# A change to a kernel

A Trainium2 kernel in Tile for eight cores. Each change is traced through the code before it is run; then its result is given, and at the end why.

## The inputs

From the reference program:

~~~python
D_MODEL = 1024
BATCH = 1
SEQ = 2048
DEPTH = 1
CHUNK = 64
Q_BLOCK = 128
EPS = 1e-6
SB_HEADS = 8
SB_HEAD_DIM = 64
SB_WIDTH = SB_HEADS * SB_HEAD_DIM
MLA_HEADS = 8
MLA_NOPE_DIM = 64
MLA_ROPE_DIM = 32
MLA_V_DIM = 64
MLA_Q_LORA = 384
MLA_KV_LORA = 256
MLA_QK_DIM = MLA_NOPE_DIM + MLA_ROPE_DIM
MLA_WIDTH = MLA_HEADS * MLA_V_DIM
ROPE_THETA = 10000.0
N_BRANCH = 2
IN_SPLIT_SIZES = (SB_WIDTH, SB_WIDTH, SB_WIDTH, SB_WIDTH,
                  MLA_Q_LORA, MLA_KV_LORA, MLA_ROPE_DIM, MLA_WIDTH,
                  N_BRANCH * D_MODEL)
IN_COLS = sum(IN_SPLIT_SIZES)
kernel_name = "hybrid_stickbreaking_mla_gated_block"
_drawn_inputs = setup_float32
def setup_float32(seed: int = 0) -> dict:
    key = jax.random.key(0)
    ks = jax.random.split(key, 16)
    f32 = jnp.float32
    def nrm(k, shape, fan_in):
        return jax.random.normal(k, shape, f32) * (fan_in ** -0.5)
    def gain(k, n):
        return 1.0 + 0.01 * jax.random.normal(k, (DEPTH, n), f32)
    return {
        "x": jax.random.normal(ks[0], (BATCH, SEQ, D_MODEL), f32),
        "norm_in_g": gain(ks[1], D_MODEL),
        "w_in": nrm(ks[2], (DEPTH, D_MODEL, IN_COLS), D_MODEL),
        "b_gate": 0.1 * jax.random.normal(ks[3], (DEPTH, N_BRANCH * D_MODEL), f32),
        "q_norm_g": gain(ks[4], MLA_Q_LORA),
        "w_q_up": nrm(ks[5], (DEPTH, MLA_Q_LORA, MLA_HEADS * MLA_QK_DIM), MLA_Q_LORA),
        "kv_norm_g": gain(ks[6], MLA_KV_LORA),
        "w_kv_up": nrm(ks[7], (DEPTH, MLA_KV_LORA, MLA_HEADS * (MLA_NOPE_DIM + MLA_V_DIM)), MLA_KV_LORA),
        "w_o_sb": nrm(ks[8], (DEPTH, SB_WIDTH, D_MODEL), SB_WIDTH),
        "w_o_mla": nrm(ks[9], (DEPTH, MLA_WIDTH, D_MODEL), MLA_WIDTH),
        "w_out": nrm(ks[10], (DEPTH, D_MODEL, D_MODEL), D_MODEL),
        "norm_f_g": 1.0 + 0.01 * jax.random.normal(ks[11], (D_MODEL,), f32),
    }
def setup_float32(seed=0):
    import zlib
    import numpy as np
    out = dict(_drawn_inputs(seed))
    spreads = {}
    factors = {'norm_in_g': 8.0, 'b_gate': 7.292, 'q_norm_g': 8.0, 'kv_norm_g': 8.0, 'norm_f_g': 5.653}
    for name, (base, spread) in spreads.items():
        noise = np.random.default_rng([zlib.crc32(name.encode()), seed]).standard_normal(out[name].shape)
        drawn = base * np.exp(spread * noise) if base else spread * noise
        out[name] = __import__('jax').numpy.asarray(drawn.astype(out[name].dtype))
    for name, factor in factors.items():
        out[name] = (out[name] * factor).astype(out[name].dtype)
    return out
def setup_inputs():
    return {k: jnp.asarray(v).astype(jnp.bfloat16) for k, v in setup_float32(0).items()}
~~~

## The kernel

This version passes the check below.

~~~python
import numpy as np
import ml_dtypes
import concourse.bass as bass
from concourse import mybir
F32 = mybir.dt.float32
BF = mybir.dt.bfloat16
HF = mybir.dt.float16
ALU = mybir.AluOpType
AF = mybir.ActivationFunctionType
AX = mybir.AxisListType
GROUPS = [list(range(8))]
EPS = 1e-6
NEG = -1.0e30
def input_shard_spec():
    return {}
def _rope_table():
    half = 16
    inv = (10000.0 ** (-np.arange(half, dtype=np.float32) / half)).astype(np.float32)
    out = np.zeros((8, 128, 2, 256), np.float32)
    for r in range(8):
        pos = np.concatenate([t * 1024 + r * 128 + np.arange(128) for t in range(2)]).astype(np.float32)
        ang = inv[:, None] * pos[None, :]
        c, s = np.cos(ang), np.sin(ang)
        for hh in range(4):
            b = hh * 32
            out[r, b:b + 16, 0] = c
            out[r, b + 16:b + 32, 0] = c
            out[r, b:b + 16, 1] = -s
            out[r, b + 16:b + 32, 1] = s
    return out
def _consts():
    c = np.zeros((128, 1344), np.float32)
    c[:, 0:128] = np.eye(128)
    a = np.arange(128)[:, None]
    b = np.arange(128)[None, :]
    c[:, 128:256] = NEG
    c[:, 256:384] = np.where(a < b, 0.0, NEG)
    c[0:64, 384:448] = NEG
    c[64:128, 448:512] = NEG
    c[:, 512:640] = np.where(a >= b, -1.0, 0.0)
    c[:, 640:768] = -1.0
    c[:, 960:1088] = np.eye(128, k=1) - np.eye(128)
    c[127, 1088] = 1.0
    c[127, 1216:1344] = 1.0
    c[:, 768:896] = NEG
    c[64:128, 896:960] = NEG
    return c.astype(ml_dtypes.bfloat16)
def kernel(tc, ins, outs):
    nc = tc.nc
    out = outs[0]
    x = ins["x"]
    w_in = ins["w_in"]
    pid = nc.sync.partition_id()
    ET = mybir.EngineType
    def a2a(pairs):
        outs_ = [o for o, _, _ in pairs]
        with tc.collective(replica_groups=GROUPS, shared_outs=outs_, sems=len(pairs)) as cc:
            incs = []
            for (o, i, kind), s in zip(pairs, cc.sems):
                if kind == "a2a":
                    incs.append(cc.remote_dma_broadcast_einops(o, i, remote_sem=s, rearrange="R p S f -> S p R f"))
                else:
                    incs.append(cc.remote_dma_broadcast_einops(o, i, remote_sem=s, repeat="R p f -> S p R f"))
            for (o, i, kind), s, n in zip(pairs, cc.sems, incs):
                cc.wait_inc(s, n, acquire=[o])
    def after(ins_, dep):
        tc.add_manual_dep(ins_.ins, dep.ins.name, mybir.DependencyInfo(mybir.DependencyClass.Sync, mybir.DependencyReason.DATA), reason="queue order of the loads")
    ps = tc.psum_pool(name="ps", bufs=1)
    P = tc.sbuf_pool(name="pers", bufs=1)
    man = tc.manual_schedule(engines={ET.PE, ET.Activation, ET.DVE, ET.SP})
    with ps as ps, P as P, man:
        def zt(name="z"):
            return ps.tile([128, 1024], F32, name=name, tag="z", bufs=3)
        def split(z, a):
            return z[:].rearrange("p (a b) -> p a b", a=a)
        cst = P.tile([128, 1344], BF, name="cst")
        ident = cst[:, 0:128]
        tri1 = cst[:, 256:384]
        tri2 = cst[:, 128:384]
        mask_m1 = cst[:, 384:448]
        mask_m2 = cst[:, 448:512]
        negU = cst[:, 512:640]
        negI = cst[:, 640:768]
        shd = cst[:, 960:1088]
        sh0 = cst[:, 1088:1216]
        last = cst[:, 1216:1344]
        identh = P.tile([128, 128], HF, name="identh")
        zeros = P.tile([128, 1], F32, name="zeros")
        nhalf = P.tile([128, 1], F32, name="nhalf")
        x_sb = P.tile([128, 2, 1024], BF, name="x_sb")
        xT = P.tile([128, 8, 256], HF, name="xT")
        vecT = P.tile([128, 32], F32, name="vecT")
        gfb = P.tile([128, 1024], BF, name="gfb")
        rQK = P.tile([128, 8, 256], HF, name="rQK")
        rKQ = P.tile([128, 8, 256], HF, name="rKQ")
        rV = P.tile([128, 8, 128], HF, name="rV")
        dV = P.tile([128, 16, 64], HF, name="dV")
        rM = P.tile([97, 8, 512], HF, name="rM")
        rVm = P.tile([128, 8, 128], BF, name="rVm")
        vaug = P.tile([128, 16, 65], BF, name="vaug")
        gsig = P.tile([128, 16, 256], HF, name="gsig")
        silug = P.tile([128, 8, 256], HF, name="silug")
        wgr = P.tile([128, 8, 8, 2, 64], BF, name="wgr")
        wgl = [P.tile([128, 8, 1024], BF, name=f"wgl{i}", tag=f"wgl{i}", bufs=1) for i in range(2)]
        cd = nc.inline_tensor(_consts(), name="cst_tab")
        rd = nc.inline_tensor(_rope_table(), name="rope_tab")
        win_v = w_in[0].rearrange("(k p) c -> p k c", p=128)
        nc.vector.memset(zeros[:], 0.0)
        nc.vector.memset(nhalf[:], -0.5)
        nc.gpsimd.memset(rM[96:97, :, 256:512], 1.0)
        nc.gpsimd.memset(vaug[:, :, 64:65], 2.0)
        with tc.sbuf_pool(name="ph1", bufs=1) as S:
            wqk = S.tile([128, 8, 1024], BF, name="wqk")
            wv = S.tile([128, 8, 512], BF, name="wv")
            wg = S.tile([128, 8, 1024], BF, name="wg")
            wc = S.tile([128, 8, 672], BF, name="wc")
            wqu = S.tile([128, 3, 768], BF, name="wqu")
            wkvu = S.tile([128, 2, 1024], BF, name="wkvu")
            rope = S.tile([128, 2, 256], F32, name="rope")
            vec = S.tile([32, 128], BF, name="vec")
            st = S.tile([128, 8], F32, name="st")
            for t in range(2):
                nc.sync.dma_start(out=x_sb[:, t, :], in_=x[0, bass.ds(t * 1024 + pid * 128, 128), :])
            nc.scalar.dma_start(out=cst[:], in_=cd[:, :])
            nc.scalar.dma_start(out=vec[0:8, :], in_=ins["norm_in_g"][0].rearrange("(a b) -> a b", b=128))
            nc.scalar.dma_start(out=vec[8:24, :], in_=ins["b_gate"][0].rearrange("(a b) -> a b", b=128))
            nc.scalar.dma_start(out=vec[24:27, :], in_=ins["q_norm_g"][0].rearrange("(a b) -> a b", b=128))
            nc.scalar.dma_start(out=vec[27:29, :], in_=ins["kv_norm_g"][0].rearrange("(a b) -> a b", b=128))
            nc.scalar.activation(st[:, 7:8], nhalf[:], AF.Abs_reciprocal_sqrt)
            for i in range(2):
                nc.sync.dma_start(out=wqk[:, :, i * 512:(i + 1) * 512], in_=win_v[:, :, i * 512:(i + 1) * 512])
            nc.sync.dma_start(out=wc[:], in_=win_v[:, :, 2048:2720])
            nc.sync.dma_start(out=wv[:], in_=win_v[:, :, 1024:1536])
            nc.sync.dma_start(out=wqu[:], in_=ins["w_q_up"][0].rearrange("(k p) c -> p k c", p=128))
            nc.sync.dma_start(out=wkvu[:], in_=ins["w_kv_up"][0].rearrange("(k p) c -> p k c", p=128))
            nc.sync.dma_start(out=rope[:], in_=rd[bass.ds(pid, 1), :, :, :].rearrange("o p a b -> (o p) a b"))
            nc.vector.tensor_copy(identh[:], ident)
            vp = ps.tile([128, 2048], BF, name="vp", tag="z", bufs=3)
            nc.tensor.transpose(vp[:, 0:29], vec[0:29, :], cst[0:29, 0:29])
            nc.vector.tensor_copy(vecT[:, 0:29], vp[:, 0:29])
            gsc = S.tile([128, 5], F32, name="gsc")
            nc.vector.tensor_scalar_mul(gsc[:, 0:3], vecT[:, 24:27], float(np.sqrt(384.0 / 96.0)))
            nc.vector.tensor_scalar_mul(gsc[:, 3:5], vecT[:, 27:29], 16.0)
            ones = S.tile([128, 128], BF, name="ones")
            nc.vector.memset(ones[:], 1.0)
            sqj = S.tile([128, 2, 1024], BF, name="sqj")
            dg = S.tile([128, 2, 128], HF, name="dg")
            nc.scalar.activation(sqj[:, 0], x_sb[:, 0, :], AF.Square, accum_out=st[:, 0:1])
            nc.vector.scalar_tensor_tensor(sqj[:, 1], x_sb[:, 1, :], 1.0, x_sb[:, 1, :], ALU.mult, ALU.mult, accum_out=st[:, 1:2])
            hps = []
            for t in range(2):
                nc.vector.tensor_scalar(st[:, 2 + t:3 + t], st[:, t:t + 1], 1.0 / 1024, EPS, ALU.mult, ALU.add)
                nc.scalar.activation(st[:, 2 + t:3 + t], st[:, 2 + t:3 + t], AF.Abs_reciprocal_sqrt)
                nc.vector.tensor_scalar(dg[:, t, :], identh[:], st[:, 2 + t:3 + t], None, ALU.mult)
                hp = zt("hp")
                hps.append(hp)
                for k in range(8):
                    nc.tensor.matmul(hp[:, k * 128:(k + 1) * 128], x_sb[:, t, k * 128:(k + 1) * 128], dg[:, t, :], start=True, stop=True)
            nc.vector.tensor_tensor(xT[:, :, 0:128], split(hps[0], 8), vecT[:, 0:8].unsqueeze(2).to_broadcast([128, 8, 128]), ALU.mult)
            for k in range(8):
                nc.scalar.activation(xT[:, k, 128:256], hps[1][:, k * 128:(k + 1) * 128], AF.Copy, scale=vecT[:, k:k + 1])
            def heads(z, dst, cols, scale=None):
                zz = split(z, 4)
                dv = dst[:, :, cols].rearrange("p (a e) f -> p a e f", e=2)
                if scale is None:
                    nc.scalar.copy(dv[:, :, 0, :], zz[0:64])
                    return nc.vector.tensor_copy(dv[:, :, 1, :], zz[64:128])
                nc.scalar.mul(dv[:, :, 0, :], zz[0:64], scale)
                return nc.vector.tensor_scalar_mul(dv[:, :, 1, :], zz[64:128], scale)
            sQK = S.tile([128, 8, 256], HF, name="sQK")
            for i in range(2):
                z = zt()
                for e in range(4):
                    c0 = (i * 4 + e) * 128
                    for k in range(8):
                        nc.tensor.matmul(z[:, e * 256:(e + 1) * 256], wqk[:, k, c0:c0 + 128], xT[:, k, :], start=(k == 0), stop=(k == 7))
                qk_done = heads(z, sQK[i * 64:(i + 1) * 64], slice(0, 256), 0.125 if i == 0 else None)
            a2a([(rQK[:], sQK[:], "a2a"), (rKQ[0:64], sQK[64:128], "a2a"), (rKQ[64:128], sQK[0:64], "a2a")])
            for i in range(2):
                d = nc.sync.dma_start(out=wg[:, :, i * 512:(i + 1) * 512], in_=win_v[:, :, (1536, 2720)[i]:(2048, 3232)[i]])
                after(d, qk_done)
            wkr = S.tile([128, 8, 64], BF, name="wkr")
            nc.gpsimd.tensor_copy(wkr[:, :, 0:32], wc[:, :, 640:672])
            nc.gpsimd.tensor_copy(wkr[:, :, 32:48], wc[:, :, 656:672])
            nc.gpsimd.tensor_copy(wkr[:, :, 48:64], wc[:, :, 640:656])
            wqr = S.tile([128, 3, 2, 8, 32], BF, name="wqr")
            wqu_v = wqu[:].rearrange("p k (h e) -> p k h e", e=96)
            wqn = S.tile([128, 3, 8, 64], BF, name="wqn")
            wkn = S.tile([128, 2, 8, 64], BF, name="wkn")
            wkv_v = wkvu[:].rearrange("p k (h e) -> p k h e", e=128)
            for j in range(3):
                nc.gpsimd.tensor_copy(wqn[:, j], wqu_v[:, j, :, 0:64])
            for j in range(2):
                nc.gpsimd.tensor_copy(wkn[:, j], wkv_v[:, j, :, 0:64])
            for j in range(3):
                nc.gpsimd.tensor_copy(wqr[:, j, 0, :, :], wqu_v[:, j, :, 64:96])
                nc.gpsimd.tensor_copy(wqr[:, j, 1, :, 0:16], wqu_v[:, j, :, 80:96])
                nc.gpsimd.tensor_copy(wqr[:, j, 1, :, 16:32], wqu_v[:, j, :, 64:80])
            latA, latB = zt("latA"), zt("latB")
            dsts = [latA[:, 0:256], latA[:, 256:512], latA[:, 512:768], latB[:, 0:256], latB[:, 256:512], latA[0:64, 768:1024]]
            sq = S.tile([128, 5, 256], BF, name="sq")
            for j in (0, 1, 2, 5, 3, 4):
                for k in range(8):
                    lw = wkr[:, k, :] if j == 5 else wc[:, k, j * 128:(j + 1) * 128]
                    nc.tensor.matmul(dsts[j], lw, xT[:, k, :], start=(k == 0), stop=(k == 7))
                if j == 2:
                    nc.scalar.activation(sq[:, 0:3, :], latA[:, 0:768].rearrange("p (a b) -> p a b", a=3), AF.Square)
            nc.scalar.activation(sq[:, 3:5, :], latB[:, 0:512].rearrange("p (a b) -> p a b", a=2), AF.Square)
            sM = S.tile([96, 8, 512], HF, name="sM")
            kt1 = S.tile([32, 256], F32, name="kt1")
            kt2 = S.tile([32, 256], F32, name="kt2")
            nc.vector.tensor_tensor(kt1[:], latA[0:32, 768:1024], rope[0:32, 0, :], ALU.mult)
            nc.vector.tensor_tensor(kt2[:], latA[32:64, 768:1024], rope[32:64, 1, :], ALU.mult)
            nc.vector.tensor_tensor(kt1[:], kt1[:], kt2[:], ALU.add)
            sV = S.tile([128, 8, 2, 64], HF, name="sV")
            zv = zt("zv")
            for t in range(2):
                for k in range(8):
                    nc.tensor.matmul(zv[:, t * 512:(t + 1) * 512], xT[:, k, t * 128:(t + 1) * 128], wv[:, k, :], start=(k == 0), stop=(k == 7))
                if t == 0:
                    for b, js in ((0, (0, 1, 2)), (1, (3, 4))):
                        for i, j in enumerate(js):
                            nc.tensor.matmul(latB[:, 512 + b * 256:768 + b * 256], ones[:], sq[:, j, :], start=(i == 0), stop=(i == len(js) - 1))
            cn = S.tile([128, 5, 256], HF, name="cn")
            inv = S.tile([128, 2, 256], F32, name="inv")
            nc.vector.tensor_scalar(inv[:, 0, :], latB[:, 512:768], 384.0 * EPS, None, ALU.add)
            nc.vector.tensor_scalar(inv[:, 1, :], latB[:, 768:1024], 256.0 * EPS, None, ALU.add)
            nc.scalar.activation(inv[:], inv[:], AF.Abs_reciprocal_sqrt)
            for j in range(5):
                nc.vector.scalar_tensor_tensor(cn[:, j, :], dsts[j], gsc[:, j:j + 1], inv[:, 0 if j < 3 else 1, :], ALU.mult, ALU.mult)
            v_done = nc.scalar.copy(sV[:].rearrange("p s t f -> p t s f"), zv[:].rearrange("p (t a b) -> p t a b", t=2, a=8))
            a2a([(rV[:], sV[:].rearrange("p s t f -> p s (t f)"), "a2a")])
            d = nc.sync.dma_start(out=wgl[0][:], in_=win_v[:, :, 3232:4256])
            after(d, v_done)
            nc.vector.tensor_copy(sM[64:96, :, 256:512], kt1[:].unsqueeze(1).to_broadcast([32, 8, 256]))
            z = zt()
            for e in range(4):
                for j in range(3):
                    nc.tensor.matmul(z[:, e * 256:(e + 1) * 256], wqn[:, j, e * 2:e * 2 + 2, :], cn[:, j, :], start=(j == 0), stop=(j == 2))
            heads(z, sM[0:64], slice(0, 256))
            z = zt()
            for e in range(4):
                for j in range(2):
                    nc.tensor.matmul(z[:, e * 256:(e + 1) * 256], wkn[:, j, e * 2:e * 2 + 2, :], cn[:, 3 + j, :], start=(j == 0), stop=(j == 1))
            heads(z, sM[0:64], slice(256, 512))
            z = zt()
            for v in range(2):
                for q4 in range(2):
                    for j in range(3):
                        o = (v * 2 + q4) * 256
                        nc.tensor.matmul(z[:, o:o + 256], wqr[:, j, v, q4 * 4:q4 * 4 + 4, :], cn[:, j, :], start=(j == 0), stop=(j == 2))
            r1 = S.tile([128, 2, 256], F32, name="r1")
            r2 = S.tile([128, 2, 256], F32, name="r2")
            zz = split(z, 4)
            nc.vector.tensor_tensor(r1[:], zz[:, 0:2], rope[:, 0, :].unsqueeze(1).to_broadcast([128, 2, 256]), ALU.mult)
            nc.vector.tensor_tensor(r2[:], zz[:, 2:4], rope[:, 1, :].unsqueeze(1).to_broadcast([128, 2, 256]), ALU.mult)
            for i in range(4):
                nc.vector.tensor_tensor(sM[64:96, :, 0:256].rearrange("p (q i) f -> p i q f", i=4)[:, i], r1[i * 32:(i + 1) * 32], r2[i * 32:(i + 1) * 32], ALU.add)
            sVm = S.tile([128, 8, 2, 64], BF, name="sVm")
            z = zt()
            for t in range(2):
                for j in range(2):
                    nc.tensor.matmul(z[:, t * 512:(t + 1) * 512], cn[:, 3 + j, t * 128:(t + 1) * 128], wkv_v[:, j, :, 64:128], start=(j == 0), stop=(j == 1))
            m_done = nc.scalar.copy(sVm[:].rearrange("p s t f -> p t s f"), z[:].rearrange("p (t a b) -> p t a b", t=2, a=8))
            a2a([(rM[0:96], sM[:], "a2a"), (rVm[:], sVm[:].rearrange("p s t f -> p s (t f)"), "a2a")])
            d = nc.sync.dma_start(out=wgl[1][:], in_=win_v[:, :, 4256:5280])
            after(d, m_done)
            for k in range(8):
                nc.gpsimd.tensor_copy(wgr[:, k].rearrange("p h b d -> p b h d"), wg[:, k, :].rearrange("p (b h d) -> p b h d", b=2, h=8))
            nc.gpsimd.tensor_copy(vaug[:, :, 0:64].rearrange("p (r t) f -> p r t f", t=2), rVm[:].rearrange("p r (t f) -> p r t f", t=2))
        with tc.sbuf_pool(name="ph2", bufs=1, reuse_waits="tile") as S:
            wo = S.tile([128, 8, 1024], BF, name="wo")
            for i in range(2):
                d = nc.sync.dma_start(out=wo[i * 64:i * 64 + 64, :, :], in_=ins[("w_o_sb", "w_o_mla")[i]][0].rearrange("(h p) c -> p h c", p=64))
                after(d, m_done)
            nc.sync.dma_start(out=gfb[:], in_=ins["norm_f_g"].rearrange("(o d) -> o d", o=1).to_broadcast([128, 1024]))
            osend = [S.tile([128, 8, 128], BF, name=f"os{t}") for t in range(2)]
            orecv = [S.tile([128, 8, 128], BF, name=f"or{t}") for t in range(2)]
            L = {Q: S.tile([128, 4 * Q + 4, 512], HF, name=f"L{Q}", tag=f"L{Q}", bufs=1) for Q in range(4)}
            def gate(i):
                z = zt("zg")
                for e in range(4):
                    for k in range(8):
                        lw = wgr[:, k, (i - 4) * 4 + e, :, :] if i >= 4 else wgl[i // 2][:, k, ((i % 2) * 4 + e) * 128:((i % 2) * 4 + e + 1) * 128]
                        nc.tensor.matmul(z[:, e * 256:(e + 1) * 256], lw, xT[:, k, :], start=(k == 0), stop=(k == 7))
                    yield
                if i >= 4:
                    nc.vector.tensor_copy(silug[:, (i - 4) * 4:(i - 3) * 4, :], split(z, 4))
                else:
                    nc.vector.tensor_tensor(gsig[:, i * 4:i * 4 + 4, :], split(z, 4), vecT[:, 8 + i * 4:12 + i * 4].unsqueeze(2).to_broadcast([128, 4, 256]), ALU.add)
                yield
            def gate_tanh(i):
                if i >= 4:
                    sl = silug[:, (i - 4) * 4:(i - 3) * 4, :]
                    th = S.tile([128, 4, 256], HF, name="th", tag="th", bufs=1)
                    nc.scalar.activation(th[:], sl, AF.Tanh, scale=0.5)
                    nc.vector.scalar_tensor_tensor(sl, th[:], 1.0, sl, ALU.add, ALU.mult)
                else:
                    sl = gsig[:, i * 4:i * 4 + 4, :]
                    nc.scalar.activation(sl, sl, AF.Tanh, scale=0.5)
            def qcols(tile, lo, hi, Q, c0):
                t, R0 = Q // 2, (Q % 2) * 4
                return tile[lo:hi, R0 + c0 // 128:R0 + 4, t * 128:(t + 1) * 128]
            def masks(z, Q, pr, c0):
                if pr >= 2 * Q:
                    nc.tensor.matmul(z[:, c0:c0 + 128], ident, tri1, start=False, stop=False)
                    nc.tensor.matmul(z[:, 512 + c0:768 + c0], ident, tri2, start=False, stop=False)
            def soft(Q, pr):
                c0 = 256 if pr == 2 * Q + 1 else 0
                diag = pr >= 2 * Q
                z = zt("zs")
                for i, (kk, qq, lo) in enumerate(((rKQ, rQK, 0), (rQK, rKQ, 64))):
                    kt = 2 * pr + i
                    nc.tensor.matmul(z[:, i * 512 + c0:(i + 1) * 512], kk[lo:lo + 64, kt % 8, (kt // 8) * 128:(kt // 8 + 1) * 128], qcols(qq, lo, lo + 64, Q, c0), start=True, stop=not diag)
                if diag:
                    nc.tensor.matmul(z[:, c0:c0 + 128], ident, tri1, start=False, stop=True)
                    nc.tensor.matmul(z[:, 512 + c0:768 + c0], ident, tri2, start=False, stop=True)
                nc.scalar.activation(L[Q][:, 2 * pr:2 * pr + 2, c0:512], split(z, 2)[:, :, c0:512], AF.Softplus)
            carry = {}
            def sums(Q, kt):
                Lq, nk = L[Q], 4 * Q + 4
                if kt == nk - 1:
                    carry[Q, kt] = None
                elif kt == nk - 2:
                    carry[Q, kt] = (Lq[:, nk - 1, 256:512], 256)
                else:
                    s = S.tile([128, 512], HF, name="s", tag="s", bufs=14)
                    if kt == nk - 3:
                        nc.gpsimd.memset(s[:, 0:256], 0.0)
                        nc.vector.tensor_tensor(s[:, 256:512], Lq[:, nk - 1, 256:512], Lq[:, nk - 2, 256:512], ALU.add)
                    else:
                        nc.vector.tensor_tensor(s[:], carry[Q, kt + 1][0], Lq[:, kt + 1, :], ALU.add)
                    carry[Q, kt] = (s[:], 0)
            pvs, pvm = {}, {}
            def diffv():
                z = zt("zd")
                for t in range(2):
                    zz = z[:, t * 512:(t + 1) * 512]
                    nc.tensor.matmul(zz, shd, rV[:, :, t * 64:(t + 1) * 64], start=True, stop=False)
                    nc.tensor.matmul(zz[:, 64:512], sh0, rV[:, 0:7, t * 64:(t + 1) * 64], start=False, stop=t == 0)
                    if t == 1:
                        nc.tensor.matmul(zz[:, 0:64], sh0, rV[:, 7, 0:64], start=False, stop=True)
                nc.vector.tensor_copy(dV[:], split(z, 16))
            def sb_z(Q, pr):
                c0 = 256 if pr == 2 * Q + 1 else 0
                z = zt("zb")
                for i in (1, 0):
                    kt = 2 * pr + i
                    b = i * 512
                    ca = carry[Q, kt]
                    nc.tensor.matmul(z[:, b + c0:b + 512], negU, L[Q][:, kt, c0:512], start=True, stop=ca is None)
                    if ca is not None:
                        nc.tensor.matmul(z[:, b + ca[1]:b + 512], negI, ca[0], start=False, stop=True)
                w = S.tile([128, 2, 512], HF, name="w", tag="w", bufs=3)
                nc.scalar.activation(w[:, :, c0:512], split(z, 2)[:, :, c0:512], AF.Exp)
                return w
            def sb_pv(Q, pr, w):
                if Q not in pvs:
                    pvs[Q] = ps.tile([128, 4, 64], F32, name="pvs", tag="pvs", bufs=1)
                for i in (1, 0):
                    kt = 2 * pr + i
                    for j in range(max(0, kt - 4 * Q), 4):
                        nc.tensor.matmul(pvs[Q][:, j, :], w[:, i, j * 128:(j + 1) * 128], dV[:, kt, :], start=(kt == 4 * Q + 3 and j == 3), stop=False)
                        if kt == 0:
                            jt = 4 * Q + j
                            nc.tensor.matmul(pvs[Q][:, j, :], last, rV[:, jt % 8, (jt // 8) * 64:(jt // 8 + 1) * 64], start=False, stop=(j == 3))
            def mla_z(Q, pr):
                c0 = 256 if pr == 2 * Q + 1 else 0
                diag = pr >= 2 * Q
                z = zt("zm")
                for i in range(2):
                    kt = 2 * pr + i
                    b = i * 512
                    t2 = kt // 8
                    nc.tensor.matmul(z[:, b + c0:b + 512], rM[:, kt % 8, 256 + t2 * 128:256 + (t2 + 1) * 128], qcols(rM, 0, 97, Q, c0), start=True, stop=not diag)
                    if diag:
                        o = b + c0
                        m = cst[:, 768:960] if i else mask_m2
                        nc.tensor.matmul(z[:, o:o + 64 + 128 * i], ident, m, start=False, stop=True)
                p = S.tile([128, 2, 512], BF, name="p", tag="p", bufs=3)
                nc.scalar.activation(p[:, :, c0:512], split(z, 2)[:, :, c0:512], AF.Exp)
                return p
            def mla_pv(Q, pr, p):
                if Q not in pvm:
                    pvm[Q] = ps.tile([128, 4, 65], F32, name="pvm", tag="pvm", bufs=1)
                for i in range(2):
                    kt = 2 * pr + i
                    for j in range(max(0, kt - 4 * Q), 4):
                        nc.tensor.matmul(pvm[Q][:, j, :], p[:, i, j * 128:(j + 1) * 128], vaug[:, (kt % 8) * 2 + kt // 8, :], start=(kt == 0 and j == 0), stop=(kt == 4 * Q + 3))
            def mla_max(Q):
                t, R0 = Q // 2, (Q % 2) * 4
                mc = S.tile([128, 4, 2], F32, name="mc", tag="mc", bufs=2)
                nc2 = Q // 2 + 1
                for j in range(4):
                    nk = 4 * Q + j + 1
                    for c in range(nc2):
                        n = min(8, nk - c * 8)
                        last = c == nc2 - 1
                        z = zt("zx")
                        for hh in range((n + 3) // 4):
                            m = min(4, n - hh * 4)
                            fin = last and hh == (n + 3) // 4 - 1
                            nc.tensor.matmul(z[:, hh * 512:hh * 512 + m * 128], rM[0:96, R0 + j, t * 128:(t + 1) * 128], rM[0:96, hh * 4:hh * 4 + m, 256 + c * 128:256 + (c + 1) * 128], start=True, stop=not fin)
                            if fin:
                                nc.tensor.matmul(z[:, n * 128 - 64:n * 128], ident, mask_m1, start=False, stop=True)
                        nc.vector.tensor_reduce(mc[:, j, c:c + 1], z[:, 0:n * 128], AX.X, ALU.max)
                        yield
                mb = S.tile([128, 4], HF, name="mb", tag="mb", bufs=2)
                nc.vector.tensor_reduce(mb[:], mc[:, :, 0:nc2], AX.X, ALU.max)
                yield
                mt = zt("mt")
                for j in range(4):
                    nc.tensor.matmul(mt[0:1, j * 128:(j + 1) * 128], mb[:, j:j + 1], ident, start=True, stop=True)
                nc.vector.tensor_scalar_mul(rM[96:97, R0:R0 + 4, t * 128:(t + 1) * 128], mt[0:1, 0:512].rearrange("p (a b) -> p a b", a=4), -1.0)
                yield
            def finish_quad(Q):
                t, R0 = Q // 2, (Q % 2) * 4
                ob = S.tile([128, 4, 128], BF, name="ob", tag="ob", bufs=2)
                rec = S.tile([128, 4, 1], F32, name="rec", tag="rec", bufs=2)
                nc.vector.reciprocal(rec[:], pvm[Q][:, :, 64:65])
                nc.vector.tensor_scalar_mul(ob[:, :, 0:64], pvs[Q][:], 0.5)
                nc.vector.tensor_tensor(ob[:, :, 64:128], pvm[Q][:, :, 0:64], rec[:].to_broadcast([128, 4, 64]), ALU.mult)
                yield
                tr = ps.tile([128, 2048], BF, name="tr", tag="z", bufs=3)
                for j in range(4):
                    nc.tensor.transpose(tr[:, j * 128:(j + 1) * 128], ob[:, j, :], ident)
                nc.vector.tensor_copy(osend[t][:, R0:R0 + 4, :], tr[:, 0:512].rearrange("p (a b) -> p a b", a=4))
                if Q in (2, 0):
                    a2a([(orecv[t][:], osend[t][:], "a2a")])
                yield
            def final(t):
                og = S.tile([128, 8, 128], BF, name="og", tag="og", bufs=1)
                nc.vector.tensor_tensor(og[:], orecv[t][:], silug[:, :, t * 128:(t + 1) * 128], ALU.mult)
                mT = S.tile([128, 8, 128], BF, name="mT", tag="mT", bufs=1)
                for half in range(2):
                    y = zt("y")
                    for c4 in range(4):
                        ct = half * 4 + c4
                        for hh in range(8):
                            for lo in (0, 64):
                                nc.tensor.matmul(y[:, lo * 8 + c4 * 128:lo * 8 + (c4 + 1) * 128], wo[lo:lo + 64, hh, ct * 128:(ct + 1) * 128], og[lo:lo + 64, hh, :], start=(hh == 0), stop=(hh == 7))
                        if c4 % 2 == 1:
                            yield
                    t1 = S.tile([128, 4, 128], BF, name="t1", tag="t1", bufs=2)
                    t2 = S.tile([128, 4, 128], BF, name="t2", tag="t2", bufs=2)
                    y8 = split(y, 8)
                    nc.vector.scalar_tensor_tensor(t1[:], gsig[:, half * 4:half * 4 + 4, t * 128:(t + 1) * 128], 1.0, y8[:, 0:4], ALU.add, ALU.mult)
                    nc.vector.scalar_tensor_tensor(t2[:], gsig[:, 8 + half * 4:12 + half * 4, t * 128:(t + 1) * 128], 1.0, y8[:, 4:8], ALU.add, ALU.mult)
                    nc.vector.tensor_tensor(mT[:, half * 4:half * 4 + 4, :], t1[:], t2[:], ALU.add)
                yield
                r = S.tile([128, 1024], F32, name="r", tag="r", bufs=1)
                st = S.tile([128, 4], F32, name="st2", tag="st2", bufs=2)
                j2 = S.tile([128, 1024], BF, name="j2", tag="j2", bufs=1)
                z = zt("zo")
                for half in range(2):
                    for ct in range(8):
                        nc.tensor.matmul(z[:, half * 512:(half + 1) * 512], mT[:, ct, :], wout[:, ct, half * 512:(half + 1) * 512], start=(ct == 0), stop=(ct == 7))
                    hs = slice(half * 512, (half + 1) * 512)
                    nc.vector.scalar_tensor_tensor(r[:, hs], z[:, hs], 0.5, x_sb[:, t, hs], ALU.mult, ALU.add)
                    nc.scalar.activation(j2[:, hs], r[:, hs], AF.Square, accum_out=st[:, half:half + 1])
                    yield
                nc.vector.tensor_tensor(st[:, 2:3], st[:, 0:1], st[:, 1:2], ALU.add)
                nc.vector.tensor_scalar(st[:, 2:3], st[:, 2:3], 1.0 / 1024, EPS, ALU.mult, ALU.add)
                nc.gpsimd.tensor_tensor(st[:, 3:4], st[:, 2:3], nhalf[:], ALU.pow)
                of = S.tile([128, 2, 512], BF, name="of", tag="of", bufs=1)
                ev = S.tile([128, 2, 8, 512], BF, name="ev", tag="L3", bufs=1)
                for half in range(2):
                    hs = slice(half * 512, (half + 1) * 512)
                    nc.vector.scalar_tensor_tensor(of[:, half], r[:, hs], st[:, 3:4], gfb[:, hs], ALU.mult, ALU.mult)
                a2a([(ev[:, 0], of[:, 0], "ag"), (ev[:, 1], of[:, 1], "ag")])
                ov = out[0, t * 1024:(t + 1) * 1024, :].rearrange("(r p) (h d) -> p h r d", p=128, h=2)
                for half in range(2):
                    nc.sync.dma_start(out=ov[:, half], in_=ev[:, half])
                yield
            def step(g, n=1):
                for _ in range(n):
                    next(g, None)
            def drain(g):
                for _ in g:
                    pass
            def chain(*gs):
                for g in gs:
                    yield from g
            order = [(Q, kt) for Q in (3, 2, 1, 0) for kt in range(4 * Q + 3, -1, -1)]
            done = [0]
            def more(n, lim):
                for _ in range(n):
                    if done[0] < min(lim, len(order)):
                        sums(*order[done[0]])
                        done[0] += 1
            fill = chain(gate(0), mla_max(3), gate(1), gate(2))
            for Q in (3, 2, 1, 0):
                for pr in range(2 * Q + 1, -1, -1):
                    soft(Q, pr)
                    if Q == 3:
                        more(2, 16)
                    if (Q, pr) == (3, 0):
                        diffv()
                    step(fill, 1)
            drain(fill)
            wout = P.tile([128, 8, 1024], BF, name="wout", tag="wgl0", bufs=1)
            nc.sync.dma_start(out=wout[:], in_=ins["w_out"][0].rearrange("(k p) c -> p k c", p=128))
            fills = {3: (mla_max(2), gate(4)), 2: (mla_max(1), gate(5)), 1: (mla_max(0), gate(3)), 0: (final(1),)}
            tanhs = {3: (), 2: (0, 1, 2, 4), 1: (5,), 0: (3,)}
            pend = None
            for Q in (3, 2, 1, 0):
                fill = chain(*([pend] if pend else []), *fills[Q])
                n = 2 * Q + 2
                pw = pp = None
                for i in range(n):
                    pr = n - 1 - i
                    w = sb_z(Q, pr)
                    if pp is not None:
                        mla_pv(Q, i - 1, pp)
                    step(fill)
                    pp = mla_z(Q, i)
                    if i < len(tanhs[Q]):
                        gate_tanh(tanhs[Q][i])
                    sb_pv(Q, pr, w)
                    more(2, 40)
                    step(fill)
                mla_pv(Q, n - 1, pp)
                if Q != 0:
                    drain(fill)
                pend = finish_quad(Q)
                step(pend)
            step(pend)
            drain(fill)
            drain(final(0))
~~~

## The check

Each version is built for the chip and then run in the instruction-level simulator with its race detector on. The run must end, and the outputs must be finite and agree with the reference within bounds. A version can fail by a data race, a semaphore race, a deadlock, NaN or inf, wrong values, a read of memory that it has not written, or a refusal by the build. The simulator fills memory that was never written with NaN and refuses most reads of bytes that still belong to an earlier tile. Tile gives a tile its slot at its first write; tiles of one tag take their slots in the order in which the code first writes them, while other ready work may be reordered; a deadlock over slots is found when the kernel is built.

## Change 1, to the kernel above

~~~diff
--- before.py
+++ after.py
@@ -67,7 +67,7 @@
         tc.add_manual_dep(ins_.ins, dep.ins.name, mybir.DependencyInfo(mybir.DependencyClass.Sync, mybir.DependencyReason.DATA), reason="queue order of the loads")
     ps = tc.psum_pool(name="ps", bufs=1)
     P = tc.sbuf_pool(name="pers", bufs=1)
-    man = tc.manual_schedule(engines={ET.PE, ET.Activation, ET.DVE, ET.SP})
+    man = tc.manual_schedule(engines={ET.PE, ET.Activation, ET.DVE, ET.SP, ET.Pool})
     with ps as ps, P as P, man:
         def zt(name="z"):
             return ps.tile([128, 1024], F32, name=name, tag="z", bufs=3)
@@ -109,6 +109,25 @@
         nc.vector.memset(nhalf[:], -0.5)
         nc.gpsimd.memset(rM[96:97, :, 256:512], 1.0)
         nc.gpsimd.memset(vaug[:, :, 64:65], 2.0)
+        L = {Q: P.tile([128, 4 * Q + 4, 512], HF, name=f"L{Q}", tag=f"L{Q}", bufs=1) for Q in range(4)}
+        def qcols(tile, lo, hi, Q, c0):
+            t, R0 = Q // 2, (Q % 2) * 4
+            return tile[lo:hi, R0 + c0 // 128:R0 + 4, t * 128:(t + 1) * 128]
+        def masks(z, Q, pr, c0):
+            if pr >= 2 * Q:
+                nc.tensor.matmul(z[:, c0:c0 + 128], ident, tri1, start=False, stop=False)
+                nc.tensor.matmul(z[:, 512 + c0:768 + c0], ident, tri2, start=False, stop=False)
+        def soft(Q, pr):
+            c0 = 256 if pr == 2 * Q + 1 else 0
+            diag = pr >= 2 * Q
+            z = zt("zs")
+            for i, (kk, qq, lo) in enumerate(((rKQ, rQK, 0), (rQK, rKQ, 64))):
+                kt = 2 * pr + i
+                nc.tensor.matmul(z[:, i * 512 + c0:(i + 1) * 512], kk[lo:lo + 64, kt % 8, (kt // 8) * 128:(kt // 8 + 1) * 128], qcols(qq, lo, lo + 64, Q, c0), start=True, stop=not diag)
+            if diag:
+                nc.tensor.matmul(z[:, c0:c0 + 128], ident, tri1, start=False, stop=True)
+                nc.tensor.matmul(z[:, 512 + c0:768 + c0], ident, tri2, start=False, stop=True)
+            nc.scalar.activation(L[Q][:, 2 * pr:2 * pr + 2, c0:512], split(z, 2)[:, :, c0:512], AF.Softplus)
         with tc.sbuf_pool(name="ph1", bufs=1) as S:
             wqk = S.tile([128, 8, 1024], BF, name="wqk")
             wv = S.tile([128, 8, 512], BF, name="wv")
@@ -130,9 +149,9 @@
             for i in range(2):
                 nc.sync.dma_start(out=wqk[:, :, i * 512:(i + 1) * 512], in_=win_v[:, :, i * 512:(i + 1) * 512])
             nc.sync.dma_start(out=wc[:], in_=win_v[:, :, 2048:2720])
-            nc.sync.dma_start(out=wv[:], in_=win_v[:, :, 1024:1536])
             nc.sync.dma_start(out=wqu[:], in_=ins["w_q_up"][0].rearrange("(k p) c -> p k c", p=128))
             nc.sync.dma_start(out=wkvu[:], in_=ins["w_kv_up"][0].rearrange("(k p) c -> p k c", p=128))
+            nc.sync.dma_start(out=wv[:], in_=win_v[:, :, 1024:1536])
             nc.sync.dma_start(out=rope[:], in_=rd[bass.ds(pid, 1), :, :, :].rearrange("o p a b -> (o p) a b"))
             nc.vector.tensor_copy(identh[:], ident)
             vp = ps.tile([128, 2048], BF, name="vp", tag="z", bufs=3)
@@ -179,23 +198,25 @@
             for i in range(2):
                 d = nc.sync.dma_start(out=wg[:, :, i * 512:(i + 1) * 512], in_=win_v[:, :, (1536, 2720)[i]:(2048, 3232)[i]])
                 after(d, qk_done)
+            d = nc.sync.dma_start(out=wgl[0][:], in_=win_v[:, :, 3232:4256])
+            after(d, qk_done)
             wkr = S.tile([128, 8, 64], BF, name="wkr")
-            nc.gpsimd.tensor_copy(wkr[:, :, 0:32], wc[:, :, 640:672])
-            nc.gpsimd.tensor_copy(wkr[:, :, 32:48], wc[:, :, 656:672])
-            nc.gpsimd.tensor_copy(wkr[:, :, 48:64], wc[:, :, 640:656])
+            nc.vector.tensor_copy(wkr[:, :, 0:32], wc[:, :, 640:672])
+            nc.vector.tensor_copy(wkr[:, :, 32:48], wc[:, :, 656:672])
+            nc.vector.tensor_copy(wkr[:, :, 48:64], wc[:, :, 640:656])
             wqr = S.tile([128, 3, 2, 8, 32], BF, name="wqr")
             wqu_v = wqu[:].rearrange("p k (h e) -> p k h e", e=96)
             wqn = S.tile([128, 3, 8, 64], BF, name="wqn")
             wkn = S.tile([128, 2, 8, 64], BF, name="wkn")
             wkv_v = wkvu[:].rearrange("p k (h e) -> p k h e", e=128)
             for j in range(3):
-                nc.gpsimd.tensor_copy(wqn[:, j], wqu_v[:, j, :, 0:64])
+                nc.vector.tensor_copy(wqn[:, j], wqu_v[:, j, :, 0:64])
             for j in range(2):
-                nc.gpsimd.tensor_copy(wkn[:, j], wkv_v[:, j, :, 0:64])
+                nc.vector.tensor_copy(wkn[:, j], wkv_v[:, j, :, 0:64])
             for j in range(3):
-                nc.gpsimd.tensor_copy(wqr[:, j, 0, :, :], wqu_v[:, j, :, 64:96])
-                nc.gpsimd.tensor_copy(wqr[:, j, 1, :, 0:16], wqu_v[:, j, :, 80:96])
-                nc.gpsimd.tensor_copy(wqr[:, j, 1, :, 16:32], wqu_v[:, j, :, 64:80])
+                nc.vector.tensor_copy(wqr[:, j, 0, :, :], wqu_v[:, j, :, 64:96])
+                nc.vector.tensor_copy(wqr[:, j, 1, :, 0:16], wqu_v[:, j, :, 80:96])
+                nc.vector.tensor_copy(wqr[:, j, 1, :, 16:32], wqu_v[:, j, :, 64:80])
             latA, latB = zt("latA"), zt("latB")
             dsts = [latA[:, 0:256], latA[:, 256:512], latA[:, 512:768], latB[:, 0:256], latB[:, 256:512], latA[0:64, 768:1024]]
             sq = S.tile([128, 5, 256], BF, name="sq")
@@ -213,10 +234,10 @@
             nc.vector.tensor_tensor(kt2[:], latA[32:64, 768:1024], rope[32:64, 1, :], ALU.mult)
             nc.vector.tensor_tensor(kt1[:], kt1[:], kt2[:], ALU.add)
             sV = S.tile([128, 8, 2, 64], HF, name="sV")
-            zv = zt("zv")
+            zv = [ps.tile([128, 512], F32, name=f"zv{t}", tag=("pvs", "pvm")[t], bufs=1) for t in range(2)]
             for t in range(2):
                 for k in range(8):
-                    nc.tensor.matmul(zv[:, t * 512:(t + 1) * 512], xT[:, k, t * 128:(t + 1) * 128], wv[:, k, :], start=(k == 0), stop=(k == 7))
+                    nc.tensor.matmul(zv[t][:], xT[:, k, t * 128:(t + 1) * 128], wv[:, k, :], start=(k == 0), stop=(k == 7))
                 if t == 0:
                     for b, js in ((0, (0, 1, 2)), (1, (3, 4))):
                         for i, j in enumerate(js):
@@ -228,21 +249,26 @@
             nc.scalar.activation(inv[:], inv[:], AF.Abs_reciprocal_sqrt)
             for j in range(5):
                 nc.vector.scalar_tensor_tensor(cn[:, j, :], dsts[j], gsc[:, j:j + 1], inv[:, 0 if j < 3 else 1, :], ALU.mult, ALU.mult)
-            v_done = nc.scalar.copy(sV[:].rearrange("p s t f -> p t s f"), zv[:].rearrange("p (t a b) -> p t a b", t=2, a=8))
-            a2a([(rV[:], sV[:].rearrange("p s t f -> p s (t f)"), "a2a")])
-            d = nc.sync.dma_start(out=wgl[0][:], in_=win_v[:, :, 3232:4256])
-            after(d, v_done)
+            for t in range(2):
+                nc.scalar.copy(sV[:, :, t, :], zv[t][:].rearrange("p (a b) -> p a b", a=8))
             nc.vector.tensor_copy(sM[64:96, :, 256:512], kt1[:].unsqueeze(1).to_broadcast([32, 8, 256]))
+            soft_list = [(Q, pr) for Q in (3, 2, 1, 0) for pr in range(2 * Q + 1, -1, -1)]
+            def softs(n):
+                for _ in range(n):
+                    soft(*soft_list.pop(0))
+            softs(2)
             z = zt()
             for e in range(4):
                 for j in range(3):
                     nc.tensor.matmul(z[:, e * 256:(e + 1) * 256], wqn[:, j, e * 2:e * 2 + 2, :], cn[:, j, :], start=(j == 0), stop=(j == 2))
             heads(z, sM[0:64], slice(0, 256))
+            softs(1)
             z = zt()
             for e in range(4):
                 for j in range(2):
                     nc.tensor.matmul(z[:, e * 256:(e + 1) * 256], wkn[:, j, e * 2:e * 2 + 2, :], cn[:, 3 + j, :], start=(j == 0), stop=(j == 1))
             heads(z, sM[0:64], slice(256, 512))
+            softs(1)
             z = zt()
             for v in range(2):
                 for q4 in range(2):
@@ -262,21 +288,20 @@
                 for j in range(2):
                     nc.tensor.matmul(z[:, t * 512:(t + 1) * 512], cn[:, 3 + j, t * 128:(t + 1) * 128], wkv_v[:, j, :, 64:128], start=(j == 0), stop=(j == 1))
             m_done = nc.scalar.copy(sVm[:].rearrange("p s t f -> p t s f"), z[:].rearrange("p (t a b) -> p t a b", t=2, a=8))
-            a2a([(rM[0:96], sM[:], "a2a"), (rVm[:], sVm[:].rearrange("p s t f -> p s (t f)"), "a2a")])
+            a2a([(rM[0:96], sM[:], "a2a"), (rVm[:], sVm[:].rearrange("p s t f -> p s (t f)"), "a2a"), (rV[:], sV[:].rearrange("p s t f -> p s (t f)"), "a2a")])
+            got = nc.gpsimd.tensor_copy(vaug[:, :, 0:64].rearrange("p (r t) f -> p r t f", t=2), rVm[:].rearrange("p r (t f) -> p r t f", t=2))
             d = nc.sync.dma_start(out=wgl[1][:], in_=win_v[:, :, 4256:5280])
-            after(d, m_done)
+            after(d, got)
             for k in range(8):
                 nc.gpsimd.tensor_copy(wgr[:, k].rearrange("p h b d -> p b h d"), wg[:, k, :].rearrange("p (b h d) -> p b h d", b=2, h=8))
-            nc.gpsimd.tensor_copy(vaug[:, :, 0:64].rearrange("p (r t) f -> p r t f", t=2), rVm[:].rearrange("p r (t f) -> p r t f", t=2))
         with tc.sbuf_pool(name="ph2", bufs=1, reuse_waits="tile") as S:
             wo = S.tile([128, 8, 1024], BF, name="wo")
             for i in range(2):
                 d = nc.sync.dma_start(out=wo[i * 64:i * 64 + 64, :, :], in_=ins[("w_o_sb", "w_o_mla")[i]][0].rearrange("(h p) c -> p h c", p=64))
-                after(d, m_done)
+                after(d, got)
             nc.sync.dma_start(out=gfb[:], in_=ins["norm_f_g"].rearrange("(o d) -> o d", o=1).to_broadcast([128, 1024]))
             osend = [S.tile([128, 8, 128], BF, name=f"os{t}") for t in range(2)]
             orecv = [S.tile([128, 8, 128], BF, name=f"or{t}") for t in range(2)]
-            L = {Q: S.tile([128, 4 * Q + 4, 512], HF, name=f"L{Q}", tag=f"L{Q}", bufs=1) for Q in range(4)}
             def gate(i):
                 z = zt("zg")
                 for e in range(4):
@@ -298,24 +323,6 @@
                 else:
                     sl = gsig[:, i * 4:i * 4 + 4, :]
                     nc.scalar.activation(sl, sl, AF.Tanh, scale=0.5)
-            def qcols(tile, lo, hi, Q, c0):
-                t, R0 = Q // 2, (Q % 2) * 4
-                return tile[lo:hi, R0 + c0 // 128:R0 + 4, t * 128:(t + 1) * 128]
-            def masks(z, Q, pr, c0):
-                if pr >= 2 * Q:
-                    nc.tensor.matmul(z[:, c0:c0 + 128], ident, tri1, start=False, stop=False)
-                    nc.tensor.matmul(z[:, 512 + c0:768 + c0], ident, tri2, start=False, stop=False)
-            def soft(Q, pr):
-                c0 = 256 if pr == 2 * Q + 1 else 0
-                diag = pr >= 2 * Q
-                z = zt("zs")
-                for i, (kk, qq, lo) in enumerate(((rKQ, rQK, 0), (rQK, rKQ, 64))):
-                    kt = 2 * pr + i
-                    nc.tensor.matmul(z[:, i * 512 + c0:(i + 1) * 512], kk[lo:lo + 64, kt % 8, (kt // 8) * 128:(kt // 8 + 1) * 128], qcols(qq, lo, lo + 64, Q, c0), start=True, stop=not diag)
-                if diag:
-                    nc.tensor.matmul(z[:, c0:c0 + 128], ident, tri1, start=False, stop=True)
-                    nc.tensor.matmul(z[:, 512 + c0:768 + c0], ident, tri2, start=False, stop=True)
-                nc.scalar.activation(L[Q][:, 2 * pr:2 * pr + 2, c0:512], split(z, 2)[:, :, c0:512], AF.Softplus)
             carry = {}
             def sums(Q, kt):
                 Lq, nk = L[Q], 4 * Q + 4
@@ -326,7 +333,7 @@
                 else:
                     s = S.tile([128, 512], HF, name="s", tag="s", bufs=14)
                     if kt == nk - 3:
-                        nc.gpsimd.memset(s[:, 0:256], 0.0)
+                        nc.vector.memset(s[:, 0:256], 0.0)
                         nc.vector.tensor_tensor(s[:, 256:512], Lq[:, nk - 1, 256:512], Lq[:, nk - 2, 256:512], ALU.add)
                     else:
                         nc.vector.tensor_tensor(s[:], carry[Q, kt + 1][0], Lq[:, kt + 1, :], ALU.add)
@@ -356,7 +363,7 @@
                 return w
             def sb_pv(Q, pr, w):
                 if Q not in pvs:
-                    pvs[Q] = ps.tile([128, 4, 64], F32, name="pvs", tag="pvs", bufs=1)
+                    pvs[Q] = ps.tile([128, 512], F32, name="pvs", tag="pvs", bufs=1)[:, 0:256].rearrange("p (a b) -> p a b", a=4)
                 for i in (1, 0):
                     kt = 2 * pr + i
                     for j in range(max(0, kt - 4 * Q), 4):
@@ -382,7 +389,7 @@
                 return p
             def mla_pv(Q, pr, p):
                 if Q not in pvm:
-                    pvm[Q] = ps.tile([128, 4, 65], F32, name="pvm", tag="pvm", bufs=1)
+                    pvm[Q] = ps.tile([128, 512], F32, name="pvm", tag="pvm", bufs=1)[:, 0:260].rearrange("p (a b) -> p a b", a=4)
                 for i in range(2):
                     kt = 2 * pr + i
                     for j in range(max(0, kt - 4 * Q), 4):
@@ -418,7 +425,7 @@
                 ob = S.tile([128, 4, 128], BF, name="ob", tag="ob", bufs=2)
                 rec = S.tile([128, 4, 1], F32, name="rec", tag="rec", bufs=2)
                 nc.vector.reciprocal(rec[:], pvm[Q][:, :, 64:65])
-                nc.vector.tensor_scalar_mul(ob[:, :, 0:64], pvs[Q][:], 0.5)
+                nc.vector.tensor_scalar_mul(ob[:, :, 0:64], pvs[Q], 0.5)
                 nc.vector.tensor_tensor(ob[:, :, 64:128], pvm[Q][:, :, 0:64], rec[:].to_broadcast([128, 4, 64]), ALU.mult)
                 yield
                 tr = ps.tile([128, 2048], BF, name="tr", tag="z", bufs=3)
@@ -488,20 +495,19 @@
                     if done[0] < min(lim, len(order)):
                         sums(*order[done[0]])
                         done[0] += 1
-            fill = chain(gate(0), mla_max(3), gate(1), gate(2))
-            for Q in (3, 2, 1, 0):
-                for pr in range(2 * Q + 1, -1, -1):
-                    soft(Q, pr)
-                    if Q == 3:
-                        more(2, 16)
-                    if (Q, pr) == (3, 0):
-                        diffv()
-                    step(fill, 1)
+            fill = chain(gate(0), mla_max(3), gate(1))
+            more(2 * (20 - len(soft_list)), 16)
+            while soft_list:
+                softs(1)
+                more(2, 16)
+                step(fill, 1)
+                if len(soft_list) == 5:
+                    diffv()
             drain(fill)
             wout = P.tile([128, 8, 1024], BF, name="wout", tag="wgl0", bufs=1)
             nc.sync.dma_start(out=wout[:], in_=ins["w_out"][0].rearrange("(k p) c -> p k c", p=128))
-            fills = {3: (mla_max(2), gate(4)), 2: (mla_max(1), gate(5)), 1: (mla_max(0), gate(3)), 0: (final(1),)}
-            tanhs = {3: (), 2: (0, 1, 2, 4), 1: (5,), 0: (3,)}
+            fills = {3: (gate(4), mla_max(2), gate(5)), 2: (mla_max(1), gate(2)), 1: (mla_max(0), gate(3)), 0: (final(1),)}
+            tanhs = {3: (), 2: (0, 1, 4, 5), 1: (2,), 0: (3,)}
             pend = None
             for Q in (3, 2, 1, 0):
                 fill = chain(*([pend] if pend else []), *fills[Q])
~~~

### Trace

1. The hunks.
 - The manual schedule gains `ET.Pool`.
 - `L` (tags L0 to L3), `qcols`, `masks` and `soft` move from `ph2` to before `ph1`; `L` is now made from `P`, the "pers" pool.
 - The `wv` load goes behind `wqu` and `wkvu`.
 - `wgl[0]` is loaded after `qk_done`.
 - The `wkr`, `wqn`, `wkn` and `wqr` copies move from GpSimd to VectorE.
 - `zv` becomes two one-bank PSUM tiles on tags pvs and pvm.
 - The `rV` exchange joins the third collective; four `soft` calls run inside `ph1`.
 - `got` replaces `m_done` as the dependency of later loads, and the `vaug` copy goes before the `wgr` copies.
 - `pvs` and `pvm` are declared [128, 512] and viewed smaller.
 - The memset in `sums` moves to VectorE.
 - The fill lists and tanh lists are reordered.

2. PSUM. The z tag has 3 slots of 4096 bytes, so 6 banks; pvs and pvm take 1 each: 8 banks in all. `zv[0]` and `zv[1]` are 512 fp32, 2048 bytes, one bank each. Each is the only group in its bank, so its start flag at k=0 clears no other group's bits. Could the later `pvs[3]` take the slot while `zv[0]` is still read? The readers are the two `nc.scalar.copy(sV[:, :, t, :], ...)` calls, traced before the first `sb_pv`, so the slot is released by a tracked reader. The views 0:256 and 0:260 stay inside the tile. This closes.

3. z slots in `ph1`. latA and latB hold two of three. Is a third tile needed while both are pinned? The `softs(2)` call comes after the five `cn` writes in program order, and those are the last readers of latA and latB. The tiles then go zs, zs, z, zs, z, zs, z, z, each read by an ACT or DVE instruction that depends on nothing later. There is no cycle here.

4. Operands of the early `soft`. It reads `rQK` and `rKQ`, filled by the first collective with `wait_inc(..., acquire=[o])`, and `cst`. It does not read `rV` or `rM`. The writer therefore precedes the read.

5. `rV` now arrives with the second collective, together with `rM` and `rVm`. Its first readers are `diffv` and `sb_pv`. Sixteen entries stay in `soft_list` after four are popped; `len(soft_list) == 5` is reached after the eleventh trip, so `diffv` runs exactly once, after that collective. `dV` is ready for `sb_pv`.

6. The gates. `fill` now has gate(0), mla_max(3), gate(1), drained before `wout` takes tag wgl0; gates 0 and 1 are the only users of `wgl[0]`. Gates 2 and 3 use `wgl[1]`; gates 4 and 5 use `wgr`. Tanh lists: 0, 1, 4 and 5 are run in Q=2, and gates 4 and 5 are drained at the end of Q=3. Tanh 2 runs in Q=1, after gate(2) was drained in Q=2. Tanh 3 runs in Q=0, after gate(3). `final(1)` runs in the fill of Q=0 and reads gsig rows 8:16, from gates 2 and 3: its first read is the `t2` line, several steps in, while tanh 3 is issued at i=0. The order holds.

7. The `more` count. `more(2 * (20 - len(soft_list)), 16)` with 16 left gives 8 sums, kt 15 to 8 of Q=3. They read L3 rows 9 to 15; the four softs wrote pairs 7 to 4, rows 8 to 15. This is covered.

8. VectorE copies in place of GpSimd: SBUF bf16 to SBUF bf16, the same partitions, legal. They wait for `wc`, `wqu` and `wkvu` only, which no DVE instruction feeds. No circular wait.

9. Space. Does `L` in `P` still fit beside `ph1`? `P` before the change, bytes per partition: cst 2688, identh 256, two columns 8, x_sb 4096, xT 4096, vecT 128, gfb 2048, rQK 4096, rKQ 4096, rV 2048, dV 2048, rM 8192, rVm 2048, vaug 2080, gsig 8192, silug 4096, wgr 16384, wgl 32768. The sum is 99,368.

10. `ph1`: wqk 16384, wv 8192, wg 16384, wc 10752, wqu 4608, wkvu 4096, rope 2048, vec 256, st 32, gsc 20, ones 256, sqj 4096, dg 512, sQK 4096, wkr 1024, wqr 3072, wqn 3072, wkn 2048, sq 2560, sM 8192, kt1 and kt2 2048, sV 2048, cn 2560, inv 2048, r1 and r2 4096, sVm 2048. The sum is 106,548. Every one has its own tag with one slot, so nothing inside the pool is shared.

11. Before the change the two pools held 99,368 + 106,548 = 205,916 bytes. The Trainium skill's SBUF page gives 224 KiB active, about 208 KiB (212,992 bytes) usable after the descriptor scratch. The passing code fits with about 7 KB to spare, padding aside.

12. `L` is (4 + 8 + 12 + 16) × 512 × 2 = 40,960 bytes. It used to sit in `ph2`, which opens after `ph1` closes and reuses its bytes. Now 205,916 + 40,960 = 246,876 bytes, above 212,992 and also above the whole active 229,376.

13. Does assignment at first write rescue it? Inside `ph1` only L3 is written, as the four softs are all Q=3: 16,384 bytes, giving 222,300, still above 212,992. Giving back dead `ph1` tiles such as `wqk` before that pool closes would make room, but no printed line asks for that: `ph1` has no reuse option, and no `ph1` tag is shared. Nothing in the diff shrinks a `ph1` or `P` tile.

14. In `ph2`, `ev` keeps tag "L3" in pool `S`, where no other tile now has that tag: a new 16,384-byte slot. `ph2` loses 40,960 and regains 16,384, so its own peak is not the concern; the peak is in `ph1`.

15. Weighing. Synchronisation, slots and indices traced clean. The space sum exceeds the limit by about 34 KB with all of `L`, or 9 KB with L3 alone, and a build-time refusal precedes any run. The forecast is that the build finds no space for `L` beside `ph1`. What remains uncertain is whether the allocator can reclaim dead tiles of an open pool.

Verdict before the run: the build refuses it (chance of passing: 21 in 100).

### Result

The version was refused by the build.

~~~text
ValueError: Not enough space for pool "ph1" with 104.0625 kb per partition, max_allocated=0 in MemoryType.SB. There was 70.75 kb per partition left
Pool allocated at kernel.py:152
~~~

## Trying a fix

Step 12 found it: "pers" with all of `L` leaves 70.75 kb, while "ph1" needs 104.0625. Keeping only L3 early returns 24 kb; `wg`, loaded after `qk_done`, can take the dead `wqk` slot for 16 more. `ev` must follow L3 into `P`, since "ph2" is equally tight.

~~~diff
--- before.py
+++ after.py
@@ -110,5 +110,5 @@
         nc.gpsimd.memset(rM[96:97, :, 256:512], 1.0)
         nc.gpsimd.memset(vaug[:, :, 64:65], 2.0)
-        L = {Q: P.tile([128, 4 * Q + 4, 512], HF, name=f"L{Q}", tag=f"L{Q}", bufs=1) for Q in range(4)}
+        L = {3: P.tile([128, 16, 512], HF, name="L3", tag="L3", bufs=1)}
         def qcols(tile, lo, hi, Q, c0):
             t, R0 = Q // 2, (Q % 2) * 4
@@ -130,7 +130,6 @@
             nc.scalar.activation(L[Q][:, 2 * pr:2 * pr + 2, c0:512], split(z, 2)[:, :, c0:512], AF.Softplus)
         with tc.sbuf_pool(name="ph1", bufs=1) as S:
-            wqk = S.tile([128, 8, 1024], BF, name="wqk")
+            wqk = S.tile([128, 8, 1024], BF, name="wqk", tag="wqg", bufs=1)
             wv = S.tile([128, 8, 512], BF, name="wv")
-            wg = S.tile([128, 8, 1024], BF, name="wg")
             wc = S.tile([128, 8, 672], BF, name="wc")
             wqu = S.tile([128, 3, 768], BF, name="wqu")
@@ -196,4 +195,5 @@
                 qk_done = heads(z, sQK[i * 64:(i + 1) * 64], slice(0, 256), 0.125 if i == 0 else None)
             a2a([(rQK[:], sQK[:], "a2a"), (rKQ[0:64], sQK[64:128], "a2a"), (rKQ[64:128], sQK[0:64], "a2a")])
+            wg = S.tile([128, 8, 1024], BF, name="wg", tag="wqg", bufs=1)
             for i in range(2):
                 d = nc.sync.dma_start(out=wg[:, :, i * 512:(i + 1) * 512], in_=win_v[:, :, (1536, 2720)[i]:(2048, 3232)[i]])
@@ -303,4 +303,5 @@
             osend = [S.tile([128, 8, 128], BF, name=f"os{t}") for t in range(2)]
             orecv = [S.tile([128, 8, 128], BF, name=f"or{t}") for t in range(2)]
+            L.update({Q: S.tile([128, 4 * Q + 4, 512], HF, name=f"L{Q}", tag=f"L{Q}", bufs=1) for Q in range(3)})
             def gate(i):
                 z = zt("zg")
@@ -471,5 +472,5 @@
                 nc.gpsimd.tensor_tensor(st[:, 3:4], st[:, 2:3], nhalf[:], ALU.pow)
                 of = S.tile([128, 2, 512], BF, name="of", tag="of", bufs=1)
-                ev = S.tile([128, 2, 8, 512], BF, name="ev", tag="L3", bufs=1)
+                ev = P.tile([128, 2, 8, 512], BF, name="ev", tag="L3", bufs=1)
                 for half in range(2):
                     hs = slice(half * 512, (half + 1) * 512)
~~~

Moving L0 to L2 back raises the space left from 70.75 to 94.75 kb, and sharing lowers "ph1" to 88.0625. In "ph2", need and space both fall by 16 kb against the passing kernel. All four early softs use L3. The `wg` loads already follow the last `wqk` reader, and `ev` first writes after L3's readers in program order. The remaining risk is a fault of order or race that the refusal hid. Chance of passing: 77 in 100.

The patched version passed the check.

The run confirms that this placement builds and passes; the patched version was not run on a chip. The patch cures the fault. The early `soft` calls stay, but only pairs of Q=3 can run in `ph1`, since L0 to L2 now exist only in `ph2`. The `wg` loads now wait for the readers of `wqk`, which the wait on `qk_done` already followed. No run tested the `wg` or `ev` hunk alone.

## Why change 1 failed

A pool asks for its whole size as one block when it is laid out: every tag with all its slots, each padded. The message shows this, since "ph1" is refused on its full size and not on what is live at once. Pools that are open together add up; pools opened one after the other share bytes.

Before the change that second rule protected `L`: it stood in `ph2`, which opens after the `ph1` block ends, so its 40 KiB never counted beside `ph1`. "pers" stays open around both, so whatever it holds counts in both sums.

On a chip. The build refuses this version, so no program exists and nothing reaches a chip.

The trace in hindsight. The forecast was right. Steps 9 to 13 decided it, by adding up both pools.

Step 11 adds "pers" and `ph1` rightly, but the passing code does not have 7 KB to spare: its `ph2` with all of `L` takes 71,936 + 40,960 = 112,896 bytes, or 110.25 KiB, of the 110.75 KiB that "pers" leaves there, so only 512 bytes are spare. Step 10 holds: its list sums to 106,548 with padding left out. The 104.0625 KiB are 106,560 bytes, and the 12 bytes between them are what padding the 20-byte `gsc` to 32 bytes adds; they decide nothing.

Step 14 is right that `ev` had its own 16,384-byte slot, and wrong that the space of `ph2` is no concern. Its tiles apart from `L` and `ev` add up to 71,936 bytes with small tiles padded, and `ev` makes that 88,320, or 86.25 KiB, against the same 70.75 KiB. So `ph2` would not have fitted either. In the patched version it needs 94.25 KiB of 94.75, which is why `ev` had to go back to the slot of L3.

The result settles the doubt in step 15: dead tiles of an open pool are not reclaimed for the reservation, since the full 104.0625 KiB was asked for at once.

To carry over. When tiles move from a later pool into one that stays open around others, add the outer pool and each inner pool's full total in bytes against what SBUF leaves, taking each tag's slots as reserved for the whole pool.
